# A change to a kernel

A Trainium2 kernel in raw Bass. Each change is traced through the code before it is run; then its result is given, and at the end why.

## The inputs

From the reference program:

~~~python
D_MODEL = 1024
BATCH = 1
SEQ = 512
DEPTH = 1
CTX_LEN = 256
GRID_W = 64
N_MOD = 6
POOL_WINDOWS = (2, 4, 8, 16)
N_POOL_GROUPS = len(POOL_WINDOWS)
POOL_GROUP_DIM = D_MODEL // 8
D_POOL = N_POOL_GROUPS * POOL_GROUP_DIM
HEAD_DIM = 64
N_HEADS = D_MODEL // HEAD_DIM
D_RWKV = N_HEADS * HEAD_DIM
N_DIR = 2
LORA_W = 64
LORA_A = 64
LORA_G = 128
SHORT_CONV = 3
D_CONV = 3 * D_RWKV + N_DIR * LORA_W + N_DIR * LORA_A + LORA_G
N_BRANCHES = 2
D_IN = D_POOL + D_CONV + N_BRANCHES * D_MODEL
GN_EPS = 64e-5
RMS_EPS = 1e-6
DECAY_OFFSET = 0.5
N_GROUPS = 4
EXPERTS_PER_GROUP = 8
N_EXPERTS = N_GROUPS * EXPERTS_PER_GROUP
TOP_K = 2
D_EXPERT = D_MODEL // 4
kernel_name = 'hybrid_pool_rwkv7_hmoe_dit'
_drawn_inputs = setup_inputs
def setup_inputs(seed: int = 0) -> dict:
    key = jax.random.key(seed)
    ks = iter(jax.random.split(key, 40))
    L = DEPTH
    def nrm(shape, scale):
        return jax.random.normal(next(ks), shape, jnp.float32) * scale
    conv_base = jnp.array([0.25, 0.5, 0.25], jnp.float32)[None, :, None]
    return {
        'x': nrm((BATCH, SEQ, D_MODEL), 1.0),
        'c': nrm((BATCH, D_MODEL), 1.0),
        'ctx': nrm((BATCH, CTX_LEN, D_MODEL), 1.0),
        'c_ctx': nrm((D_MODEL,), 1.0),
        'ada_w': nrm((L, D_MODEL, N_MOD * D_MODEL), 0.5 * D_MODEL ** -0.5),
        'ada_b': nrm((L, N_MOD * D_MODEL), 0.02),
        'norm_gains': 1.0 + nrm((L, 4, D_MODEL), 0.05),
        'w_in': nrm((L, D_MODEL, D_IN), D_MODEL ** -0.5),
        'conv_w': conv_base + nrm((L, SHORT_CONV, D_CONV), 0.05),
        'pool_w': nrm((L, N_POOL_GROUPS, POOL_GROUP_DIM, POOL_GROUP_DIM), POOL_GROUP_DIM ** -0.5),
        'pool_scale': 1.0 + nrm((L, D_POOL), 0.05),
        'pool_proj': nrm((L, D_POOL, D_MODEL), D_POOL ** -0.5),
        'w0': jax.random.uniform(next(ks), (L, N_DIR, D_RWKV), jnp.float32, -6.0, 0.0),
        'w2': nrm((L, N_DIR, LORA_W, D_RWKV), 0.1),
        'a0': nrm((L, N_DIR, D_RWKV), 0.5),
        'a2': nrm((L, N_DIR, LORA_A, D_RWKV), 0.1),
        'g2': nrm((L, LORA_G, D_RWKV), LORA_G ** -0.5),
        'k_k': 0.85 + nrm((L, D_RWKV), 0.05),
        'k_a': 1.0 + nrm((L, D_RWKV), 0.05),
        'r_k': nrm((L, N_HEADS, HEAD_DIM), 0.1),
        'lnx_w': 1.0 + nrm((L, D_RWKV), 0.05),
        'lnx_b': nrm((L, D_RWKV), 0.02),
        'rwkv_proj': nrm((L, D_RWKV, D_MODEL), D_RWKV ** -0.5),
        'w_out': nrm((L, D_MODEL, D_MODEL), D_MODEL ** -0.5),
        'router_group_w': nrm((L, D_MODEL, N_GROUPS), D_MODEL ** -0.5),
        'router_group_b': nrm((L, N_GROUPS), 0.01),
        'router_expert_w': nrm((L, D_MODEL, N_EXPERTS), D_MODEL ** -0.5),
        'router_expert_b': nrm((L, N_EXPERTS), 0.01),
        'expert_w_gate': nrm((L, N_EXPERTS, D_MODEL, D_EXPERT), D_MODEL ** -0.5),
        'expert_w_up': nrm((L, N_EXPERTS, D_MODEL, D_EXPERT), D_MODEL ** -0.5),
        'expert_w_down': nrm((L, N_EXPERTS, D_EXPERT, D_MODEL), D_EXPERT ** -0.5),
    }
def setup_inputs(seed=0):
    import zlib
    import numpy as np
    out = dict(_drawn_inputs(seed))
    spreads = {}
    factors = {'lnx_b': 3.52}
    for name, (base, spread) in spreads.items():
        noise = np.random.default_rng([zlib.crc32(name.encode()), seed]).standard_normal(out[name].shape)
        drawn = base * np.exp(spread * noise) if base else spread * noise
        out[name] = __import__('jax').numpy.asarray(drawn.astype(out[name].dtype))
    for name, factor in factors.items():
        out[name] = (out[name] * factor).astype(out[name].dtype)
    return out
~~~

## The kernel

This version passes the check below. Parts that the changes do not touch are left out, as marked.

~~~python
from contextlib import ExitStack
import concourse.bass as bass
import numpy as np
from concourse import mybir
F32 = mybir.dt.float32
U32 = mybir.dt.uint32
I32 = mybir.dt.int32
ALU = mybir.AluOpType
ACT = mybir.ActivationFunctionType
AX = mybir.AxisListType
ds = bass.ds
P = 128
D = 1024
KT = D // P
SEQ, CTX = 512, 256
# ... lines 16 to 22 left out
NG, EPG, NE = 4, 8, 32
FE = 256
GN_EPS, RMS_EPS = 64e-5, 1e-6
# ... lines 26 to 46 left out
    rows = SEQ // GRID_W
# ... lines 48 to 57 left out
def flat(ap, at, n):
    names = "abcdefg"[:len(ap.shape)]
    return ap.rearrange(f"{' '.join(names)} -> ({' '.join(names)})")[ds(at, n)]
class Order:
    def __init__(self, sem, names):
        self.sem, self.names = sem, names
        self.at = {n: k + 1 + len(names) for k, n in enumerate(names)}
# ... lines 65 to 74 left out
    NT, NF, H = TOK // P, 2 * D // 512, 32
    with ExitStack() as ctx:
        sb = lambda n, s, d=F32: ctx.enter_context(nc.sbuf_tensor(n, s, d))
        sem = lambda n: ctx.enter_context(nc.semaphore(n))
        xs, st = sb("x_tiles", [P, NT, D]), sb("x_stat", [P, 4, NT])
        spare = g["bonus"][:, :, :].rearrange("p k t -> p (k t)")
        xn, sq = spare[:, 0:2 * D].rearrange("p (u n) -> p u n", u=2), spare[:, 2 * D:3 * D]
        rows = spare[:, 3 * D:4 * D].rearrange("p (q n) -> p q n", q=NF // 2)
        cvec, sig, both = sb("cvec", [P, 2, KT]), sb("csig", [P, 2, KT]), sb("csilu", [P, 2, KT])
        lhs, ones, bias = sb("clhs", [P, KT, 2 * H]), sb("ones_row", [1, 2 * H]), sb("ada_bias", [1, 2 * D])
# ... lines 85 to 89 left out
        c_loaded, small = sem("c_loaded"), sem("small")
        sig_s, lhs_s, summed, meaned, root_s, normed, turned, raw_s = (sem(f"bg_{n}") for n in ("sig", "lhs", "summed", "meaned", "root", "normed", "turned", "raw"))
        mod_s, rows_s, cols_s, ready = sem("bg_mod"), sem("bg_rows"), sem("bg_cols"), sem("bg_ready")
        hT, mod = g["hT"], g["mod"]
        with nc.Block() as block:
            @block.sync
            def _(sp):
                sp.dma_start(cvec[:, :, :], I["cvecs"]).then_inc(c_loaded, 16)
                for t in range(NT):
                    src = I["ctx"][t * P:t * P + P, :] if t < CTX // P else I["x"][(t - 2) * P:(t - 1) * P, :]
                    sp.dma_start(xs[:, t, :], src).then_inc(x_loaded[t], 16)
                sp.dma_start(g["masks"][:, :, :], I["masks"]).then_inc(small, 16)
                sp.dma_start(g["chan"][:, :], I["chan"]).then_inc(small, 16)
                sp.dma_start(bias[:, :], I["ada_b"][:, 0:2 * D]).then_inc(small, 16)
                for n in range(NF):
                    sp.dma_start(w[:, n, :, :], I["ada_w"][n]).then_inc(w_loaded[n], 16)
                sp.dma_start(lr_w[:, :, :, :], I["w_lr"]).then_inc(lr_loaded, 16)
# ... lines 107 to 188 left out
        sb = lambda n, s, d=F32: ctx.enter_context(nc.sbuf_tensor(n, s, d))
        sem = lambda n: ctx.enter_context(nc.semaphore(n))
# ... lines 191 to 193 left out
        hT, xw, xa, xg, chan = g["hT"], g["xw"], g["xa"], g["xg"], g["chan"]
        with nc.Block() as block:
            @block.sync
            def _(sp):
                first_loads(sp)
            @block.tensor
            def _(pe):
                pe.wait_ge(wl, 16)
                for j in range(3):
                    for part, (a, n) in enumerate(((CTX, SEQ), (0, CTX))):
                        if j == 2 and part == 1:
                            continue
                        for k in range(KT):
                            last = pe.matmul(ps[j][part][:, 0:n], w[:, j, k, :], hT[:, k, a:a + n], start=(k == 0), stop=(k == KT - 1))
                    last.then_inc(mm, 1)
# ... lines 209 to 231 left out
            def _(act):
                act.wait_ge(cv, 1)
                for d in range(2):
                    h = slice(64 * d, 64 * d + 64)
                    act.activation(xw[h, d, :], y[h, 0, :], ACT.Tanh)
                act.wait_ge(cv, 3)
                act.activation(xg[:, :], y[:, 2, CTX:TOK], ACT.Sigmoid)
def prepare_buffers(nc, ctx):
    sb = lambda n, s: ctx.enter_context(nc.sbuf_tensor(n, s, F32))
    return sb("pr_w", [P, 2, PREPW]), sb("pr_par", [P, 2, NPAR]), [ctx.enter_context(nc.semaphore(f"pr_wl{u}")) for u in range(2)]
def prepare(nc, g, I, w, par, wload):
    with ExitStack() as ctx:
        sb = lambda n, s, d=F32: ctx.enter_context(nc.sbuf_tensor(n, s, d))
        sem = lambda n: ctx.enter_context(nc.semaphore(n))
# ... lines 246 to 264 left out
        stored = [sem("pr_st0"), sem("pr_st1")]
        vstored = sem("pr_vst")
        hT, heads = g["hT"], g["mask"]("heads")
# ... lines 268 to 275 left out
        def body(u):
            return w[:, u, :].rearrange("p (j n) -> p j n", n=P), lambda q: par[:, u, q:q + 1]
        with nc.Block() as block:
            @block.sync
            def _(sp):
# ... lines 281 to 283 left out
                NV, NO = CHUNKS * P * C, CHUNKS * P * 2 * C
                def store(m, at, at_v):
                    sp.wait_ge(dve_s, dve_o.value("conv_v", m))
                    sp.dma_start(flat(g["v_dram"], at_v, NV).rearrange("(c p t) -> p c t", c=CHUNKS, p=P),
                                 v[:, :].rearrange("p (c t) -> p c t", t=C)).then_inc(vstored, 16)
# ... lines 289 to 354 left out
            def _(act):
                act_o.start(act)
                with act.Fori(0, KT // 2) as i:
                    for u in range(2):
# ... lines 359 to 371 left out
                        def sig(name):
# ... lines 373 to 400 left out
            def _(pool):
                pool_o.start(pool)
                with pool.Fori(0, KT // 2) as i:
                    for u in range(2):
                        m = i * 2 + u
                        rate = rates[:, u, :, :]
                        pool.wait_ge(dve_s, dve_o.value("kraw", m))
                        for d in range(2):
                            pool.wait_ge(act_s, act_o.value(f"sig_a{d}", m))
                            pool.tensor_tensor(kd[:, d, :], rate[:, d, :], k_ka[:, :], ALU.mult)
                            pool.drain()
                            pool_o.done(f"kd{d}", pool.tensor_tensor(kd[:, d, :], kd[:, d, :], k_rest[:, :], ALU.add))
            @block.vector
            def _(dve):
# ... lines 415 to 417 left out
                dve.drain()
                dve.memset(reset[:, 0, :, 0:1], 0.0)
# ... lines 420 to 425 stand in the diff
                        wv, pr = body(u)
                        m = i * 2 + u
                        mreg = dve.snap(i * 2 + u)
# ... lines 429 to 469 left out
                        for d in range(2):
# ... lines 471 to 475 left out
                            dve.wait_ge(stored[d], (m + 1) * 32)
# ... lines 477 to 482 left out
def recurrence_units():
    out = []
    for i in range(-1, CHUNKS + 1):
# ... lines 486 to 490 left out
        rows_of = lambda *parts: [("Z", n, part) for part in parts] if n < CHUNKS else []
        out += front("G2") + front("Tr1") + front("Vt") + back("P")[0:1] + front("X2") + back("P")[1:2]
        out += front("G4") + front("Tr2") + back("XTr") + front("X4") + back("U")
        out += front("G8") + front("Tr4") + back("Y") + front("X8") + back("S") + rows_of(0, 1)
# ... lines 495 to 501 stand in the diff
    unit_at = {x: n for n, x in enumerate(UNITS)}
    pe_at = {x: n + 1 for n, x in enumerate(UNITS)}
# ... lines 504 to 525 left out
    with ExitStack() as ctx:
        sem = lambda nm: ctx.enter_context(nc.semaphore(nm))
        sb = lambda nm, s: ctx.enter_context(nc.sbuf_tensor(f"rc_{nm}", [P, 2] + s, F32))
# ... lines 529 to 540 left out
        def slot(stage, i, d):
            return bank[:, unit_at[(stage, i, d)] % 4, :, :]
        with nc.Block() as block:
            @block.sync
            def _(sp):
                NO, NV, NY = P * 2 * C, P * C, P * KT * C
# ... lines 547 to 555 left out
                def store(i):
                    sp.wait_ge(dve_s, dve_at[("Y", i, 1)])
                    for d in range(2):
                        at = (chunk_of(d, i) - CTX_CHUNKS) * NY
                        sp.dma_start(g["y_chunks"][d:d + 1, at:at + NY].rearrange("a (p n) -> (a p) n", p=P),
                                     yc[i % 2][:, d, :, :, :].rearrange("p q s t -> p (q s t)")).then_inc(y_stored[i % 2], 16)
# ... lines 562 to 603 left out
                def turn(stage, i, d, src, n=Q):
                    out = begin(stage, i, d)
                    for q in range(n):
                        last = pe.transpose(out[:, q // Q, q % Q * P:q % Q * P + P], src(q), g["ident"])
                    last.then_inc(pe_s, 1)
# ... lines 609 to 731 left out
            def _(act):
                for s, i, d in UNITS:
                    u = i % 2
                    src = slot(s, i, d)
                    turned = src[:, 0, :].rearrange("p (q b t) -> p q b t", q=Q, b=2)
                    if (s, i, d) in act_at or s == "P":
                        act.wait_ge(pe_s, pe_at[(s, i, d)])
                    if s == "Z":
                        w, at = 2 * C if i >= CTX_CHUNKS else C, d % 2 * Q
# ... lines 741 to 753 left out
                    elif s == "XTr":
                        act.activation(X[:, d, :, :, :], turned, ACT.Copy).then_inc(act_s, 1)
                    elif s == "U":
                        act.activation(UV[u][0:HD, d, 1::2, :, :], turned[0:HD], ACT.Copy).then_inc(act_s, 1)
                    elif s[0] == "G":
                        act.activation(G[:, d, :, :, :], src[:, :, 0:Q * C].rearrange("p s (q t) -> p s q t", q=Q), ACT.Copy).then_inc(act_s, 1)
                    elif s[0:2] == "Tr":
                        act.activation(Tt[:, d, :, :, :], turned, ACT.Copy).then_inc(act_s, 1)
            @block.gpsimd
            def _(pool):
                for i in range(CHUNKS):
                    u = i % 2
                    if i >= 2:
                        pool.wait_ge(pe_s, pe_at[("Tr16", i - 2, 1)])
                        pool.wait_ge(dve_s, dve_at[("turned", i - 2, 1)])
# ... lines 769 to 776 left out
                    for d in range(2):
                        both = g["masks"][:, MASKS.index("both") + d, :]
                        pool.wait_ge(act_s, act_at[("Z", i, 2 * d + 1)])
                        for side in range(2):
                            first = Z[u][OWN[side], d, :, side::2, 0:C]
                            pool.tensor_tensor(first, first, both[OWN[side], 0:C].unsqueeze(1).unsqueeze(1).to_broadcast([HD, 2, Q, C]), ALU.mult)
                        if i >= CTX_CHUNKS:
                            second = Z[u][:, d, :, :, C:P].rearrange("p b i t -> p (b i) t")
# ... lines 785 to 793 stand in the diff
                level = lambda b, d: mask(f"level{b}", d, C).unsqueeze(1).unsqueeze(1).to_broadcast([P, 2, Q, C]).bitcast(U32)
                dve.memset(S[:, :, :, :], 0.0)
                dve.drain().then_inc(state_s, 1)
                for s, i, d in by_dve:
                    u = i % 2
                    if s not in ("T1", "turned"):
                        dve.wait_ge(pe_s, pe_at[(s, i, d)])
                        src = slot(s, i, d)
                        by_side = src[:, :, 0:Q * C].rearrange("p k (q t) -> p k q t", q=Q)
                    if s == "T1":
# ... lines 804 to 806 left out
                        for side in range(2):
                            at = OWN[side]
# ... lines 809 to 820 left out
                    elif s == "U":
                        turned = src[:, 0, :].rearrange("p (q b t) -> p q b t", q=Q, b=2)
                        dve.tensor_copy(UV[u][HD:P, d, 0::2, :, :], turned[HD:P]).then_inc(dve_s, 1)
# ... lines 824 to 833 left out
def pool_buffers(nc, ctx):
    sb = lambda n, s: ctx.enter_context(nc.sbuf_tensor(n, s, F32))
    space = sb("pl_w_box", [P, KT * D])
    return {"w": space[:, 0:KT * 512].rearrange("p (k n) -> p k n", k=KT), "pw": sb("pl_pw", [P, 4, P]), "u": sb("pl_u", [P, SEQ // P, 512]),
            "box": space[:, KT * 512:].rearrange("p (j t n) -> p j t n", j=2, n=SEQ), "w_out": space[:, :].rearrange("p (k n) -> p k n", k=KT),
            "pw_loaded": ctx.enter_context(nc.semaphore("pl_pw_loaded")),
            "loaded": ctx.enter_context(nc.semaphore("pl_loaded")), "boxed": [ctx.enter_context(nc.semaphore(f"pl_box{j}")) for j in range(2)]}
def read_out(nc, g, I, ry, pb):
    with ExitStack() as ctx:
        sb = lambda n, s, d=F32: ctx.enter_context(nc.sbuf_tensor(n, s, d))
        sem = lambda n: ctx.enter_context(nc.semaphore(n))
# ... lines 845 to 848 left out
        sq, rs = sb("ro_sq", [P, 2, SEQ]), sb("ro_rs", [P, 4, SEQ])
# ... lines 850 to 854 left out
        loaded, y_loaded = sem("ro_loaded"), [sem(f"ro_y{k}") for k in range(2)]
        mean_s, cen_s, sq_s, var_s, rs_s, yn_s = sem("ro_means"), sem("ro_centred"), sem("ro_squared"), sem("ro_vars"), sem("ro_rstd"), sem("ro_normed")
        gate, gated = sem("ro_gates"), sem("ro_gated")
# ... lines 858 to 861 left out
            def _(sp):
                sp.dma_start(pb["w"][:, :, :], I["w_pool"]).then_inc(pb["loaded"], 16)
                sp.dma_start(g2[:, :], I["g2"]).then_inc(loaded, 16)
                for d in range(2):
                    sp.dma_start(y[:, d, :, :, :].rearrange("p c k t -> p c (k t)"),
                                 g["y_chunks"][d:d + 1, :].rearrange("a (c p n) -> (a p) c n", c=LAT_CHUNKS, p=P)).then_inc(y_loaded[d], 16)
                sp.dma_start(pb["pw"][:, :, :], I["pool_w"]).then_inc(pb["pw_loaded"], 16)
                for j in range(2):
                    sp.dma_start(pb["box"][:, j, :, :], I["pool_box"][j]).then_inc(pb["boxed"][j], 16)
# ... lines 871 to 954 left out
def pooling(nc, g, I, py, pb, next_loads):
    NT = SEQ // P
    with ExitStack() as ctx:
        sb = lambda n, s, d=F32: ctx.enter_context(nc.sbuf_tensor(n, s, d))
        sem = lambda n: ctx.enter_context(nc.semaphore(n))
# ... lines 960 to 965 left out
            def _(sp):
                for j in (2, 3):
                    sp.wait_ge(d_ps, j - 1)
                    sp.dma_start(box[:, j % 2, :, :], I["pool_box"][j]).then_inc(boxed[j % 2], 16)
                next_loads(sp)
# ... lines 971 to 985 left out
            def _(dve):
                for j in range(4):
                    dve.wait_ge(d_ps, j + 1)
                    dve.tensor_copy(diff[:, j, :], ps[4 + j][:, :]).then_inc(d_sb, 1)
            @block.scalar
            def _(act):
                for j in range(4):
                    act.wait_ge(y_ps, j + 1)
                    act.activation(py[:, j, :], ps[j][:, :], ACT.Copy, scale=g["chan"][:, 41 + j:42 + j])
MG = 2 * KT + 4 + KT
def merge_buffers(nc, ctx):
    return ctx.enter_context(nc.sbuf_tensor("mg_w", [P, 2, MG, P], F32)), [ctx.enter_context(nc.semaphore(f"mg_loaded{u}")) for u in range(2)]
def merge(nc, g, I, py, ry, merged, w, loaded, next_loads):
    NR, HK = 4 * D // 512, KT // 2
    with ExitStack() as ctx:
        sb = lambda n, s, d=F32: ctx.enter_context(nc.sbuf_tensor(n, s, d))
        sem = lambda n: ctx.enter_context(nc.semaphore(n))
        sig = sb("mg_sig", [P, 2, 2, SEQ])
        acc, brow = sb("mg_acc", [P, 2, 512]), sb("mg_brow", [1, 2, 512])
# ... lines 1005 to 1010 left out
        hT = g["hT"]
        with nc.Block() as block:
            @block.sync
            def _(sp):
# ... lines 1015 to 1018 left out
                for m in range(KT):
# ... lines 1020 to 1027 left out
                    if m + 2 < KT:
                        sp.wait_ge(made["rp"], m + 1)
                        sp.dma_start(w[:, m % 2, :, :], I["w_merge"][m + 2].rearrange("p (m n) -> p m n", m=MG)).then_inc(loaded[m % 2], 16)
# ... lines 1031 to 1035 left out
            def _(pe):
                def rest(n, bank):
                    pe.wait_ge(half_read, 2 * n + 2)
                    pe.matmul(bank[0:32, :], g["mask"]("ones")[:, 0:32], acc[:, n % 2, :], start=True, stop=True).then_inc(row_s, 1)
                for m in range(KT):
                    u = m % 2
                    pe.wait_ge(loaded[u], (m // 2 + 1) * 16)
# ... lines 1043 to 1046 left out
                    for j, (name, w0, n, src) in enumerate((("gp", 0, KT, None), ("gr", KT, KT, None), ("pp", 2 * KT, 4, py), ("rp", 2 * KT + 4, KT, ry))):
# ... lines 1048 to 1050 left out
                        for k in range(n):
                            rhs = hT[:, k, CTX:TOK] if src is None else src[:, k, :]
                            last = pe.matmul(ps[u][j][:, :], w[:, u, w0 + k, :], rhs, start=(k == 0), stop=(k == n - 1))
# ... lines 1054 to 1059 stand in the diff
                    u = m % 2
                    if m >= 2:
                        act.wait_ge(merged_s, m - 1)
                    for k, name in enumerate(("gp", "gr")):
                        act.wait_ge(made[name], m + 1)
                        act.activation(sig[:, u, k, :], ps[u][k][:, :], ACT.Sigmoid).then_inc(opened, 1)
# ... lines 1066 to 1095 left out
def project_out(nc, g, I, merged, x1, logits, w, w_loaded):
    NT = SEQ // P
    with ExitStack() as ctx:
        sb = lambda n, s, d=F32: ctx.enter_context(nc.sbuf_tensor(n, s, d))
        sem = lambda n: ctx.enter_context(nc.semaphore(n))
        rows = sb("po_rows", [P, 3, D])
        gains = sb("po_gains", [P, 2, D])
        rw, rb = sb("po_rw", [P, KT, 36]), sb("po_rb", [1, 36])
        sq = sb("po_sq", [P, D])
        f = sb("po_f", [P, 2, D])
        fT = sb("po_fT", [P, 2, KT, P])
        st = sb("po_st", [P, NT, 8])
# ... lines 1108 to 1110 left out
        loaded, xload = sem("po_loaded"), sem("po_x")
# ... lines 1112 to 1140 left out
                def turn(t):
                    pe.wait_ge(dve_f, t + 1)
                    if t:
                        pe.wait_ge(act_fT, t)
                    for k in range(KT):
                        last = pe.transpose(pt[:, k, :], f[:, t % 2, k * P:k * P + P], g["ident"])
                    last.then_inc(pe_t, 1)
# ... lines 1148 to 1207 left out
PAIRS = NE // 2
FIXED, BIG, ROW_BLOCK = 6, 96, 32
HALF = (NE - FIXED) // 2
SPILL = 16
TILES = PAIRS + SPILL
WSLOTS = 6
EXPERT_W = KT * 2 * FE + 2 * D
def route(nc, g, I, logits, R, w, wl):
    NT, NR = SEQ // P, NE - FIXED
    with ExitStack() as ctx:
        sb = lambda n, s, d=F32: ctx.enter_context(nc.sbuf_tensor(n, s, d))
        sem = lambda n: ctx.enter_context(nc.semaphore(n))
# ... lines 1220 to 1231 left out
        tokid, slot, tile_n, at = sb("rt_tokid", [P, 2, NT]), sb("rt_slot", [P, 2, NT]), sb("rt_tile_n", [P, 2 * NT, 1]), sb("rt_at", [P, 2 * NT])
# ... lines 1233 to 1244 left out
        with nc.Block() as block:
            @block.sync
            def _(sp):
                for u in range(WSLOTS):
                    load_expert(sp, I, w, wl, u, u * P * EXPERT_W)
# ... lines 1250 to 1265 left out
            def _(act):
                act.wait_ge(ex, 1)
                act.activation(eg[:, :, :], tg[:, :, :], ACT.Exp).then_inc(ex_done, 1)
                act.wait_ge(ex, 2)
                act.activation(e2[:, :, :], mb[:, :, :], ACT.Exp).then_inc(ex_done, 1)
# ... lines 1271 to 1284 left out
            def _(dve):
# ... lines 1286 to 1384 left out
                dve.tensor_copy(R["tok"][:, :], pt[:, :])
                dve.tensor_copy(R["slot"][:, :, :], slot[:, :, :])
                tt(cmp_spill, incl[:, :].unsqueeze(1).to_broadcast([P, SPILL, NE]), spill_n[:, :].unsqueeze(2).to_broadcast([P, SPILL, NE]), ALU.is_le)
                red(ovq[:, :].unsqueeze(2), cmp_spill, ALU.add)
                ts(ovq[:, :], ovq[:, :], float(NE - 1), None, ALU.min)
                dve.tensor_copy(R["spill_expert"][:, :], ovq[:, :])
                dve.tensor_copy(R["spill_tiles"][:, :], incl[:, NE - 1:NE])
def expert_weights(nc, ctx):
    w = ctx.enter_context(nc.sbuf_tensor("ex_w", [P, WSLOTS, EXPERT_W], F32))
# ... lines 1394 to 1400 stand in the diff
        spare = g["bonus"][:, :, :].rearrange("p k t -> p (k t)")
        xe, y = (spare[:, a * 2 * D:(a + 1) * 2 * D].rearrange("p (v n) -> p v n", v=2) for a in range(2))
        xT = g["hT"][:, :, :].rearrange("p k t -> p (k t)")[:, SEQ * KT:SEQ * KT + 2 * D].rearrange("p (v k n) -> p v k n", v=2, k=KT)
        idx = sb("ex_idx", [P, 1, 1], U32)
        sg = sb("ex_sig", [P, 2, FE])
        h = sb("ex_h", [P, 2, FE])
        hT = sb("ex_hT", [P, 2, 2, P])
        p_x = ctx.enter_context(nc.psum_tensor("ex_px", [P, KT, P], F32))
        p_gu = [ctx.enter_context(nc.psum_tensor(f"ex_pgu{u}", [P, 2 * FE], F32)) for u in range(2)]
        p_h = [ctx.enter_context(nc.psum_tensor(f"ex_ph{u}", [P, 2, P], F32)) for u in range(2)]
        p_y = ctx.enter_context(nc.psum_tensor("ex_py", [P, D], F32))
# ... lines 1412 to 1417 stand in the diff
            a, b = 2 * p % WSLOTS, (2 * p + 1) % WSLOTS
            first = (P // 2 if 2 * p < FIXED else BIG) // ROW_BLOCK
            return a, b, [a] * first + [b] * (len(BLOCKS) - first)
        def gather(pool, v, list_):
            return pool.indirect_dma_start(out=xe[:, v, :], out_offset=None, in_=g["f_dram"],
                                           in_offset=bass.IndirectOffsetOnAxis(ap=list_, axis=0))
        def turn(pe, v):
            for k in range(KT):
                last = pe.transpose(p_x[:, k, :], xe[:, v, k * P:k * P + P], g["ident"])
            return last
        def turn_h(pe, v):
            for k in range(2):
                last = pe.transpose(p_h[v][:, k, :], h[:, v, k * P:k * P + P], g["ident"])
            return last
        def copy_xT(act, v):
# ... lines 1433 to 1450 stand in the diff
                for p in range(FIXED // 2, PAIRS):
                    r = p - FIXED // 2
                    sp.wait_ge(s["down"], r + 1)
# ... lines 1454 to 1459 stand in the diff
                    if p >= 2:
                        pool.wait_ge(s["turned"], p - 1)
# ... lines 1462 to 1475 stand in the diff
                    pe.wait_ge(g["gathered"][p % 2], (p // 2 + 1) * 16)
                    turn(pe, p % 2).then_inc(s["turned"], 1)
                def gate_up(p):
                    v = p % 2
                    a, b, place = places(p)
                    pe.wait_ge(s["xT"], p + 1)
                    for u, n in ((a, 2 * p), (b, 2 * p + 1)):
                        pe.wait_ge(wl[u], (n // WSLOTS + 1) * 16)
                    for k in range(KT):
                        for rows, u in zip(BLOCKS, place):
                            last = pe.matmul(p_gu[v][rows, :], xT[:, v, k, rows], up(u)[:, k, :], start=(k == 0), stop=(k == KT - 1))
                    last.then_inc(s["gu"], 1)
                def turn_hidden(p):
                    pe.wait_ge(s["h"], p + 1)
                    turn_h(pe, p % 2).then_inc(s["hturned"], 1)
                def down(p):
                    v = p % 2
                    pe.wait_ge(s["hT"], p + 1)
                    if p:
                        pe.wait_ge(s["y"], p)
                    for q in range(2):
                        for k in range(2):
                            for rows, u in zip(BLOCKS, places(p)[2]):
                                last = pe.matmul(p_y[rows, q * 512:q * 512 + 512], hT[:, v, k, rows], dn(u)[:, k, q * 512:q * 512 + 512], start=(k == 0), stop=(k == 1))
                    last.then_inc(s["down"], 1)
                turn_tokens(0)
                gate_up(0)
                turn_tokens(1)
                turn_hidden(0)
                for p in range(PAIRS):
                    if p + 1 < PAIRS:
                        gate_up(p + 1)
                    if p + 2 < PAIRS:
                        turn_tokens(p + 2)
# ... lines 1510 to 1515 stand in the diff
                    act.wait_ge(s["turned"], p + 1)
                    copy_xT(act, p % 2).then_inc(s["xT"], 1)
                def sig(p):
                    act.wait_ge(s["gu"], p + 1)
                    sigmoid(act, p % 2).then_inc(s["sig"], 1)
                xt(0)
                sig(0)
                xt(1)
                for p in range(PAIRS):
                    if p + 1 < PAIRS:
                        sig(p + 1)
                    if p + 2 < PAIRS:
                        xt(p + 2)
# ... lines 1529 to 1535 stand in the diff
                    dve.wait_ge(s["sig"], p + 1)
                    hidden(dve, p % 2).then_inc(s["h"], 1)
                make_h(0)
                for p in range(PAIRS):
                    dve.wait_ge(s["hturned"], p + 1)
# ... lines 1541 to 1674 stand in the diff
    out = {}
    cols = lambda v: v.reshape(-1, P).T
# ... lines 1677 to 1711 left out
    gu = np.concatenate([L["expert_w_gate"], L["expert_w_up"]], 2).reshape(NE, KT, P, 2 * FE).transpose(0, 2, 1, 3).reshape(NE, P, -1)
    dn = L["expert_w_down"].reshape(NE, 2, P, D).transpose(0, 2, 1, 3).reshape(NE, P, -1)
    out["w_experts"] = np.concatenate([gu, dn], 2)
    return {k: np.ascontiguousarray(v) for k, v in out.items()}
def program(nc, I, out):
    with ExitStack() as ctx:
        sb = lambda n, s, d=F32: ctx.enter_context(nc.sbuf_tensor(n, s, d))
# ... lines 1719 to 1722 left out
        g["noted"] = {e: ctx.enter_context(nc.semaphore(f"noted_{e}")) for e in ("dve", "pool", "sp")}
# ... lines 1724 to 1730 left out
        g["hT"] = sb("hT", [P, KT, TOK])
# ... lines 1732 to 1734 left out
        g["small"] = sb("small_sb", [P, 4])
# ... lines 1736 to 1740 left out
        g["y_set"] = ctx.enter_context(nc.semaphore("y_set"))
        with ExitStack() as inner:
            g["xw"] = inner.enter_context(nc.sbuf_tensor("xw_sb", [P, 2, TOK], F32))
            g["xa"] = inner.enter_context(nc.sbuf_tensor("xa_sb", [P, 2, TOK], F32))
# ... lines 1745 to 1749 left out
            with ExitStack() as low:
                lr_w, lr_loaded = low.enter_context(nc.sbuf_tensor("lr_w", [P, 3, KT, P], F32)), low.enter_context(nc.semaphore("lr_loaded"))
# ... lines 1752 to 1754 left out
        x1 = g["hT"][:, :, :].rearrange("p k t -> p (k t)")[:, 0:SEQ * KT].rearrange("p (t e) -> p t e", e=D)
# ... lines 1756 to 1762 stand in the diff
            py = msb("pool_y", [P, 4, SEQ])
# ... lines 1764 to 1768 left out
            w_out, w_out_loaded = pb["w_out"], mixers.enter_context(nc.semaphore("w_out_loaded"))
# ... lines 1770 to 1772 left out
            project_out(nc, g, I, merged, x1, logits, w_out, w_out_loaded)
        R = {"slot": sb("slot", [P, 2, SEQ // P], U32), "gate": sb("gate", [P, 2, SEQ // P]), "tok": sb("tok", [P, TILES], U32),
             "order": sb("order", [P, NE - FIXED], I32),
             "spill_expert": sb("spill_expert", [P, SPILL], I32), "spill_tiles": sb("spill_tiles", [P, 1], I32)}
        with ExitStack() as inner:
# ... lines 1778 to 1785 stand in the diff
    nc = bacc.Bacc("TRN2", target_bir_lowering=False, num_devices=1)
    arrays = {f"in_{k}": v for k, v in layout(inputs).items()}
    aps = {k[3:]: nc.dram_tensor(k, v.shape, mybir.dt.from_np(v.dtype), kind="ExternalInput").ap() for k, v in arrays.items()}
    out = nc.dram_tensor("out", (1, SEQ, D), F32, kind="ExternalOutput").ap()
# ... lines 1790 to 1792 left out
~~~

## The check

Each version is built for the chip and then run in the instruction-level simulator with its race detector on. The run must end, and the outputs must be finite and agree with the reference within bounds. A version can fail by a data race, a semaphore race, a deadlock, NaN or inf, wrong values, a read of memory that it has not written, or a refusal by the build. The simulator fills memory that was never written with NaN and refuses most reads of bytes that still belong to an earlier tile.

## Change 1, to the kernel above

~~~diff
--- before.py
+++ after.py
@@ -420,6 +420,7 @@
                 dve.memset(reset[:, 1, :, C - 1:C], 0.0)
                 dve.drain()
                 dve.memset(g["small"][:, 0:1], GN_EPS)
+                dve.memset(g["small"][:, 1:2], RMS_EPS)
                 dve.tensor_scalar(g["mean_w"], g["mask"]("heads"), 1.0 / HD, None, ALU.mult)
                 with dve.Fori(0, KT // 2) as i:
                     for u in range(2):
@@ -495,7 +496,7 @@
         out += front("G16") + front("Tr8") + rows_of(2) + front("X16") + rows_of(3)
         out += front("G32") + front("Tr16") + ahead("BKt") + front("X32")
     return out
-def recurrence(nc, g, I):
+def recurrence(nc, g):
     Q = KT // 2
     OWN = (slice(0, HD), slice(HD, P))
     UNITS = recurrence_units()
@@ -785,9 +786,6 @@
                             pool.drain()
                             pool.tensor_tensor(second, second, both[:, C:P].unsqueeze(1).to_broadcast([P, 2 * KT, C]), ALU.mult)
                         pool.drain().then_inc(masked_s, 1)
-                    if i < SPILL * P // SEQ:
-                        at = PAIRS * P + i * SEQ
-                        pool.dma_start(g["y_dram"][at:at + SEQ, :], I["x"]).then_inc(g["y_set"], 16)
             @block.vector
             def _(dve):
                 mask = lambda nm, d, w: g["masks"][:, MASKS.index(nm) + d, 0:w]
@@ -1054,6 +1052,10 @@
                         last.then_inc(made[name], 1)
                 pe.wait_ge(merged_s, KT - 1)
                 rest(KT - 1, ps[0][0])
+            @block.gpsimd
+            def _(pool):
+                for at in range(PAIRS * P, TILES * P, SEQ):
+                    pool.dma_start(g["y_dram"][at:at + SEQ, :], I["x"]).then_inc(g["y_set"], 16)
             @block.scalar
             def _(act):
                 for m in range(KT):
@@ -1394,7 +1396,8 @@
     return w, [ctx.enter_context(nc.semaphore(f"ex_w{u}")) for u in range(WSLOTS)]
 def load_expert(sp, I, w, wl, u, at):
     sp.dma_start(w[:, u, :], flat(I["w_experts"], at, P * EXPERT_W).rearrange("(p n) -> p n", p=P)).then_inc(wl[u], 16)
-def experts(nc, g, I, R, w, wl):
+def experts(nc, g, I, R, w, wl, x1, out):
+    NT = SEQ // P
     with ExitStack() as ctx:
         sb = lambda n, s, d=F32: ctx.enter_context(nc.sbuf_tensor(n, s, d))
         sem = lambda n: ctx.enter_context(nc.semaphore(n))
@@ -1412,6 +1415,13 @@
         NWE, NYE = P * EXPERT_W, P * D
         up = lambda u: w[:, u, 0:KT * 2 * FE].rearrange("p (k n) -> p k n", k=KT)
         dn = lambda u: w[:, u, KT * 2 * FE:].rearrange("p (k n) -> p k n", k=2)
+        tail = w[:, 2:6, :].rearrange("p u n -> p (u n)")
+        part = lambda at, n: tail[:, at * D:(at + n) * D]
+        gt, gain = part(0, 1), part(1, 1)
+        got = part(2, 2 * NT).rearrange("p (t j n) -> p t j n", t=NT, j=2)
+        sq, acc = part(10, 1), part(12, NT).rearrange("p (t n) -> p t n", t=NT)
+        y_spill = got[:, 0, 0, :]
+        st = sb("cb_st", [P, NT, 4])
         steps = ("turned", "xT", "gu", "sig", "h", "hturned", "hT", "down", "y")
         BLOCKS = [slice(b * ROW_BLOCK, (b + 1) * ROW_BLOCK) for b in range(P // ROW_BLOCK)]
         def places(p):
@@ -1433,18 +1443,37 @@
             return act.activation(xT[:, v, :, :], p_x[:, :, :], ACT.Copy)
         def sigmoid(act, v):
             return act.activation(sg[:, v, :], p_gu[v][:, 0:FE], ACT.Sigmoid)
-        def copy_y(act, v):
-            return act.activation(y[:, v, :], p_y[:, :], ACT.Copy)
+        def copy_y(act, to):
+            return act.activation(to, p_y[:, :], ACT.Copy)
         def hidden(dve, v):
             dve.tensor_tensor(sg[:, v, :], sg[:, v, :], p_gu[v][:, 0:FE], ALU.mult)
             dve.drain()
             return dve.tensor_tensor(h[:, v, :], sg[:, v, :], p_gu[v][:, FE:2 * FE], ALU.mult)
         def copy_hT(dve, v):
             return dve.tensor_copy(hT[:, v, :, :], p_h[v][:, :, :])
-        def store(eng, v, at, sem_):
-            eng.dma_start(flat(g["y_dram"], at, NYE).rearrange("(p n) -> p n", p=P), y[:, v, :]).then_inc(sem_, 16)
+        def store(eng, rows, at, sem_):
+            eng.dma_start(flat(g["y_dram"], at, NYE).rearrange("(p n) -> p n", p=P), rows).then_inc(sem_, 16)
         s = {n: sem(f"ex_{n}") for n in steps}
         yst = [sem(f"ex_y{v}_stored") for v in range(2)]
+        def gate_up_one(pe):
+            for k in range(KT):
+                last = pe.matmul(p_gu[0][:, :], xT[:, 0, k, :], up(0)[:, k, :], start=(k == 0), stop=(k == KT - 1))
+            return last
+        def down_one(pe):
+            for q in range(2):
+                for k in range(2):
+                    last = pe.matmul(p_y[:, q * 512:q * 512 + 512], hT[:, 0, k, :], dn(0)[:, k, q * 512:q * 512 + 512], start=(k == 0), stop=(k == 1))
+            return last
+        o = {n: sem(f"sp_{n}") for n in ("idx",) + steps}
+        spilled = sem("sp_spilled")
+        loaded, gathered, stored = sem("sp_w"), sem("sp_gathered"), sem("sp_stored")
+        def spill(eng, body):
+            count = eng.value_load(R["spill_tiles"][0:1, 0:1], min_val=0, max_val=SPILL)
+            with eng.Fori(0, SPILL) as i:
+                with eng.If(count > i):
+                    body(i)
+        vec_loaded, gath, combined = sem("cb_loaded"), [sem(f"cb_g{t}") for t in range(NT)], sem("cb_stored")
+        scaled_s, acc_s, root_s, normed_s, out_s = (sem(f"cb_{n}") for n in ("scaled", "acc", "root", "normed", "out"))
         with nc.Block() as block:
             @block.sync
             def _(sp):
@@ -1454,6 +1483,28 @@
                     for place, rank in zip(places(p), (r, NE - FIXED - 1 - r)):
                         e = sp.value_load(R["order"][0:1, rank:rank + 1], min_val=0, max_val=NE - 1)
                         load_expert(sp, I, w, wl, place, sp.snap(e * NWE))
+                sp.wait_ge(s["down"], PAIRS - 2)
+                sp.dma_start(gt, g["mod_rows"][:, 3 * D:4 * D].to_broadcast([P, D])).then_inc(vec_loaded, 16)
+                sp.dma_start(gain, I["gains"][2:3, :].to_broadcast([P, D])).then_inc(vec_loaded, 16)
+                sp.wait_ge(g["y_set"], SPILL * P // SEQ * 16)
+                sp.sem_inc(o["down"], 1)
+                def body(i):
+                    sp.wait_ge(s["down"], PAIRS)
+                    e = sp.value_load(R["spill_expert"][0:1, ds(i, 1)], min_val=0, max_val=NE - 1)
+                    at = sp.snap(e * NWE)
+                    at_y = sp.snap(i * NYE + PAIRS * NYE)
+                    sp.wait_ge(o["down"], i + 1)
+                    load_expert(sp, I, w, [loaded], 0, at)
+                    sp.wait_ge(o["y"], i + 1)
+                    store(sp, y_spill, at_y, stored)
+                    sp.wait_ge(stored, i * 16 + 16)
+                    sp.sem_inc(g["noted"]["sp"], 1)
+                spill(sp, body)
+                sp.sem_inc(spilled, 1)
+                for t in range(NT):
+                    sp.wait_ge(out_s, t + 1)
+                    sp.dma_start(out[0, t * P:t * P + P, :], acc[:, t, :]).then_inc(combined, 16)
+                sp.wait_ge(combined, NT * 16)
             @block.gpsimd
             def _(pool):
                 def fetch(p):
@@ -1462,14 +1513,36 @@
                     gather(pool, p % 2, R["tok"][:, p:p + 1]).then_inc(g["gathered"][p % 2], 16)
                 for p in range(3):
                     fetch(p)
-                for p in range(PAIRS):
+                def keep(p):
+                    pool.wait_ge(s["y"], p + 1)
+                    store(pool, y[:, p % 2, :], p * NYE, yst[p % 2])
+                for p in range(PAIRS - 2):
                     if p + 3 < PAIRS:
                         fetch(p + 3)
-                    pool.wait_ge(s["y"], p + 1)
-                    store(pool, p % 2, p * NYE, yst[p % 2])
+                    keep(p)
+                pool.sem_inc(o["turned"], 1)
+                def body(i):
+                    tile = pool.snap(i + PAIRS)
+                    pool.wait_ge(s["turned"], PAIRS)
+                    pool.wait_ge(o["turned"], i + 1)
+                    pool.sem_inc(g["noted"]["pool"], 1)
+                    pool.tensor_copy(idx[:, 0, :], R["tok"][:, ds(tile, 1)]).then_inc(o["idx"], 1)
+                    pool.wait_ge(o["idx"], i + 1)
+                    pool.sem_inc(g["noted"]["pool"], 1)
+                    gather(pool, 0, idx[:, 0, 0:1]).then_inc(gathered, 16)
+                spill(pool, body)
+                keep(PAIRS - 2)
+                keep(PAIRS - 1)
                 for v in range(2):
                     pool.wait_ge(yst[v], PAIRS // 2 * 16)
-                pool.wait_ge(g["y_set"], SPILL * P // SEQ * 16)
+                pool.wait_ge(spilled, 1)
+                for t in range(NT):
+                    for j in range(2):
+                        pool.indirect_dma_start(out=got[:, t, j, :], out_offset=None, in_=g["y_dram"],
+                                                in_offset=bass.IndirectOffsetOnAxis(ap=R["slot"][:, j, t:t + 1], axis=0)).then_inc(gath[t], 16)
+                for t in range(NT - 1):
+                    pool.wait_ge(normed_s, t + 1)
+                    pool.tensor_tensor(acc[:, t, :], acc[:, t, :], x1[:, t, :], ALU.add).then_inc(out_s, 1)
             @block.tensor
             def _(pe):
                 def turn_tokens(p):
@@ -1510,6 +1583,18 @@
                     down(p)
                     if p + 1 < PAIRS:
                         turn_hidden(p + 1)
+                def body(i):
+                    pe.wait_ge(gathered, (i + 1) * 16)
+                    turn(pe, 0).then_inc(o["turned"], 1)
+                    pe.wait_ge(loaded, (i + 1) * 16)
+                    pe.wait_ge(o["xT"], i + 1)
+                    gate_up_one(pe).then_inc(o["gu"], 1)
+                    pe.wait_ge(o["h"], i + 1)
+                    turn_h(pe, 0).then_inc(o["hturned"], 1)
+                    pe.wait_ge(o["hT"], i + 1)
+                    pe.wait_ge(s["y"], PAIRS)
+                    down_one(pe).then_inc(o["down"], 1)
+                spill(pe, body)
             @block.scalar
             def _(act):
                 def xt(p):
@@ -1529,7 +1614,28 @@
                     act.wait_ge(s["down"], p + 1)
                     if p >= 2:
                         act.wait_ge(yst[p % 2], p // 2 * 16)
-                    copy_y(act, p % 2).then_inc(s["y"], 1)
+                    copy_y(act, y[:, p % 2, :]).then_inc(s["y"], 1)
+                def body(i):
+                    act.wait_ge(o["turned"], i + 2)
+                    copy_xT(act, 0).then_inc(o["xT"], 1)
+                    act.wait_ge(o["gu"], i + 1)
+                    sigmoid(act, 0).then_inc(o["sig"], 1)
+                    act.wait_ge(o["down"], i + 2)
+                    copy_y(act, y_spill).then_inc(o["y"], 1)
+                spill(act, body)
+                def scale(t):
+                    act.wait_ge(gath[t], 32)
+                    act.activation(got[:, t, 0, :], got[:, t, 0, :], ACT.Copy, scale=R["gate"][:, 0, t:t + 1]).then_inc(scaled_s, 1)
+                def root(t):
+                    act.wait_ge(acc_s, t + 1)
+                    act.activation(sq, acc[:, t, :], ACT.Square, accum_out=st[:, t, 0:1])
+                    act.drain()
+                    act.activation(st[:, t, 1:2], st[:, t, 0:1], ACT.Sqrt, scale=1.0 / D, bias=g["small"][:, 1:2]).then_inc(root_s, 1)
+                scale(0)
+                for t in range(NT):
+                    if t + 1 < NT:
+                        scale(t + 1)
+                    root(t)
             @block.vector
             def _(dve):
                 def make_h(p):
@@ -1541,134 +1647,28 @@
                     copy_hT(dve, p % 2).then_inc(s["hT"], 1)
                     if p + 1 < PAIRS:
                         make_h(p + 1)
-        steps = ("idx",) + steps
-        def gate_up(pe, u, v):
-            for k in range(KT):
-                last = pe.matmul(p_gu[v][:, :], xT[:, v, k, :], up(u)[:, k, :], start=(k == 0), stop=(k == KT - 1))
-            return last
-        def down(pe, u, v):
-            for q in range(2):
-                for k in range(2):
-                    last = pe.matmul(p_y[:, q * 512:q * 512 + 512], hT[:, v, k, :], dn(u)[:, k, q * 512:q * 512 + 512], start=(k == 0), stop=(k == 1))
-            return last
-        s = {n: sem(f"sp_{n}") for n in steps}
-        loaded, gathered, stored = sem("sp_w"), sem("sp_gathered"), sem("sp_stored")
-        def spill(eng, body):
-            count = eng.value_load(R["spill_tiles"][0:1, 0:1], min_val=0, max_val=SPILL)
-            with eng.Fori(0, SPILL) as i:
-                with eng.If(count > i):
-                    body(i)
-        with nc.Block() as block:
-            @block.sync
-            def _(sp):
-                sp.sem_inc(s["down"], 1)
                 def body(i):
-                    e = sp.value_load(R["spill_expert"][0:1, ds(i, 1)], min_val=0, max_val=NE - 1)
-                    at = sp.snap(e * NWE)
-                    at_y = sp.snap(i * NYE + PAIRS * NYE)
-                    sp.wait_ge(s["down"], i + 1)
-                    load_expert(sp, I, w, [loaded], 0, at)
-                    sp.wait_ge(s["y"], i + 1)
-                    store(sp, 0, at_y, stored)
-                    sp.wait_ge(stored, i * 16 + 16)
-                    sp.sem_inc(g["noted"]["sp"], 1)
-                spill(sp, body)
-            @block.gpsimd
-            def _(pool):
-                pool.sem_inc(s["turned"], 1)
-                def body(i):
-                    tile = pool.snap(i + PAIRS)
-                    pool.wait_ge(s["turned"], i + 1)
-                    pool.sem_inc(g["noted"]["pool"], 1)
-                    pool.tensor_copy(idx[:, 0, :], R["tok"][:, ds(tile, 1)]).then_inc(s["idx"], 1)
-                    pool.wait_ge(s["idx"], i + 1)
-                    pool.sem_inc(g["noted"]["pool"], 1)
-                    gather(pool, 0, idx[:, 0, 0:1]).then_inc(gathered, 16)
-                spill(pool, body)
-            @block.tensor
-            def _(pe):
-                def body(i):
-                    pe.wait_ge(gathered, (i + 1) * 16)
-                    turn(pe, 0).then_inc(s["turned"], 1)
-                    pe.wait_ge(loaded, (i + 1) * 16)
-                    pe.wait_ge(s["xT"], i + 1)
-                    gate_up(pe, 0, 0).then_inc(s["gu"], 1)
-                    pe.wait_ge(s["h"], i + 1)
-                    turn_h(pe, 0).then_inc(s["hturned"], 1)
-                    pe.wait_ge(s["hT"], i + 1)
-                    down(pe, 0, 0).then_inc(s["down"], 1)
-                spill(pe, body)
-            @block.scalar
-            def _(act):
-                def body(i):
-                    act.wait_ge(s["turned"], i + 2)
-                    copy_xT(act, 0).then_inc(s["xT"], 1)
-                    act.wait_ge(s["gu"], i + 1)
-                    sigmoid(act, 0).then_inc(s["sig"], 1)
-                    act.wait_ge(s["down"], i + 2)
-                    copy_y(act, 0).then_inc(s["y"], 1)
-                spill(act, body)
-            @block.vector
-            def _(dve):
-                def body(i):
-                    dve.wait_ge(s["sig"], i + 1)
-                    hidden(dve, 0).then_inc(s["h"], 1)
-                    dve.wait_ge(s["hturned"], i + 1)
-                    copy_hT(dve, 0).then_inc(s["hT"], 1)
+                    dve.wait_ge(o["sig"], i + 1)
+                    hidden(dve, 0).then_inc(o["h"], 1)
+                    dve.wait_ge(o["hturned"], i + 1)
+                    copy_hT(dve, 0).then_inc(o["hT"], 1)
                 spill(dve, body)
-def combine(nc, g, I, R, x1, out):
-    NT = SEQ // P
-    with ExitStack() as ctx:
-        sb = lambda n, s, d=F32: ctx.enter_context(nc.sbuf_tensor(n, s, d))
-        sem = lambda n: ctx.enter_context(nc.semaphore(n))
-        rows = sb("cb_rows", [P, NT, 2, D])
-        gt, gain = sb("cb_gt", [P, D]), sb("cb_gain", [P, D])
-        acc = sb("cb_acc", [P, NT, D])
-        sq = sb("cb_sq", [P, D])
-        st = sb("cb_st", [P, NT, 4])
-        loaded, gath = sem("cb_loaded"), [sem(f"cb_g{t}") for t in range(NT)]
-        acc_s, sum_s, mean_s, root_s, out_s, stored = sem("cb_acc_s"), sem("cb_sum"), sem("cb_mean"), sem("cb_root"), sem("cb_out"), sem("cb_stored")
-        with nc.Block() as block:
-            @block.gpsimd
-            def _(pool):
+                dve.wait_ge(vec_loaded, 32)
+                dve.tensor_tensor(gt, gt, gain, ALU.mult)
+                def add(t):
+                    dve.wait_ge(scaled_s, t + 1)
+                    dve.wait_ge(gath[t], 32)
+                    dve.scalar_tensor_tensor(out=acc[:, t, :], in0=got[:, t, 1, :], scalar=R["gate"][:, 1, t:t + 1], in1=got[:, t, 0, :], op0=ALU.mult, op1=ALU.add).then_inc(acc_s, 1)
+                add(0)
                 for t in range(NT):
-                    for j in range(2):
-                        pool.indirect_dma_start(out=rows[:, t, j, :], out_offset=None, in_=g["y_dram"],
-                                                in_offset=bass.IndirectOffsetOnAxis(ap=R["slot"][:, j, t:t + 1], axis=0)).then_inc(gath[t], 16)
-            @block.sync
-            def _(sp):
-                sp.dma_start(gt[:, :], g["mod_rows"][:, 3 * D:4 * D].to_broadcast([P, D])).then_inc(loaded, 16)
-                sp.dma_start(gain[:, :], I["gains"][2:3, :].to_broadcast([P, D])).then_inc(loaded, 16)
-                for t in range(NT):
-                    sp.wait_ge(out_s, t + 1)
-                    sp.dma_start(out[0, t * P:t * P + P, :], acc[:, t, :]).then_inc(stored, 16)
-                sp.wait_ge(stored, NT * 16)
-            @block.scalar
-            def _(act):
-                for t in range(NT):
-                    act.wait_ge(acc_s, t + 1)
-                    act.activation(sq[:, :], acc[:, t, :], ACT.Square, accum_out=st[:, t, 0:1])
-                    act.drain().then_inc(sum_s, 1)
-                    act.wait_ge(mean_s, t + 1)
-                    act.activation(st[:, t, 2:3], st[:, t, 1:2], ACT.Sqrt).then_inc(root_s, 1)
-            @block.vector
-            def _(dve):
-                dve.wait_ge(loaded, 32)
-                dve.tensor_tensor(gt[:, :], gt[:, :], gain[:, :], ALU.mult)
-                for t in range(NT):
-                    dve.wait_ge(gath[t], 32)
-                    dve.tensor_scalar(rows[:, t, 0, :], rows[:, t, 0, :], R["gate"][:, 0, t:t + 1], None, ALU.mult)
+                    if t + 1 < NT:
+                        add(t + 1)
+                    dve.wait_ge(root_s, t + 1)
+                    dve.reciprocal(st[:, t, 2:3], st[:, t, 1:2])
                     dve.drain()
-                    dve.scalar_tensor_tensor(out=acc[:, t, :], in0=rows[:, t, 1, :], scalar=R["gate"][:, 1, t:t + 1], in1=rows[:, t, 0, :], op0=ALU.mult, op1=ALU.add).then_inc(acc_s, 1)
-                for t in range(NT):
-                    dve.wait_ge(sum_s, t + 1)
-                    dve.tensor_scalar(st[:, t, 1:2], st[:, t, 0:1], 1.0 / D, RMS_EPS, ALU.mult, ALU.add).then_inc(mean_s, 1)
-                    dve.wait_ge(root_s, t + 1)
-                    dve.reciprocal(st[:, t, 3:4], st[:, t, 2:3])
-                    dve.drain()
-                    dve.scalar_tensor_tensor(out=acc[:, t, :], in0=acc[:, t, :], scalar=st[:, t, 3:4], in1=gt[:, :], op0=ALU.mult, op1=ALU.mult)
-                    dve.drain()
-                    dve.tensor_tensor(acc[:, t, :], acc[:, t, :], x1[:, t, :], ALU.add).then_inc(out_s, 1)
+                    dve.scalar_tensor_tensor(out=acc[:, t, :], in0=acc[:, t, :], scalar=st[:, t, 2:3], in1=gt, op0=ALU.mult, op1=ALU.mult).then_inc(normed_s, 1)
+                dve.drain()
+                dve.tensor_tensor(acc[:, NT - 1, :], acc[:, NT - 1, :], x1[:, NT - 1, :], ALU.add).then_inc(out_s, 1)
 def layout(a):
     a = {k: np.asarray(v) for k, v in a.items()}
     L = {k: (v[0] if k not in ("x", "ctx", "c", "c_ctx") else v) for k, v in a.items()}
@@ -1756,7 +1756,7 @@
         logits = sb("logits", [P, SEQ // P, 36])
         with ExitStack() as mixers:
             msb = lambda n, s: mixers.enter_context(nc.sbuf_tensor(n, s, F32))
-            recurrence(nc, g, I)
+            recurrence(nc, g)
             ry, merged = msb("rwkv_y", [P, KT, SEQ]), msb("merged", [P, KT, SEQ])
             pb = pool_buffers(nc, mixers)
             read_out(nc, g, I, ry, pb)
@@ -1778,8 +1778,7 @@
             w, wl = expert_weights(nc, inner)
             route(nc, g, I, logits, R, w, wl)
             g["gathered"] = [inner.enter_context(nc.semaphore(f"ex_gathered{v}")) for v in range(2)]
-            experts(nc, g, I, R, w, wl)
-        combine(nc, g, I, R, x1, out)
+            experts(nc, g, I, R, w, wl, x1, out)
 def kernel(**inputs):
     import concourse.bacc as bacc
     from concourse.bass_utils import run_bass_kernel_spmd
~~~

### Trace

1. Hunks in order.
- `prepare`: a DVE memset of `g["small"][:, 1:2]` to RMS_EPS.
- `recurrence`: loses `I` and its pool DMAs into `y_dram`; its call follows.
- `merge`: a gpsimd body issues those DMAs, semaphore `y_set`.
- `experts`: gains `x1, out`. `tail` reuses weight slots 2 to 5 for `gt`, `gain`, `got`, `sq`, `acc`, `y_spill`. `copy_y` and `store` take rows.
- The spill block is folded into the main block with semaphores `o[...]` and `spilled`. PE, ACT, DVE and sp each run it after the pairs, pool before `keep(14)` and `keep(15)`.
- `combine` is folded in: semaphores `vec_loaded`, `gath`, `scaled_s`, `acc_s`, `root_s`, `normed_s`, `out_s`, `combined`. Part of the last add moves to pool.

2. `small[:, 1:2]`. It is written in `prepare`, an earlier block, and read as the Sqrt bias in `root`. `[P, 1]` pointer biases are legal on ScalarE. Sqrt(scale·sum + bias) with scale 1/D equals the former mean plus eps. Whether unprinted lines use column 1 cannot be seen.

3. `y_set`. `range(2048, 4096, 512)` gives 4 DMAs of 16, total 64; sp waits for `SPILL * P // SEQ * 16` = 4·16 = 64 before `sp.sem_inc(o["down"], 1)`. Spill stores follow on sp. The final pool gathers wait for `spilled`, which sp increments after that wait. Closed for both readers.

4. Do tail buffers overlap live weights? EXPERT_W = 8·512 + 2048 = 6144 = 6·D. Slot 2 is units 0 to 5, slot 3 is 6 to 11, slot 4 is 12 to 17. `gt` and `gain` are units 0 and 1, `got` is 2 to 9, `sq` 10, `acc` 12 to 15. Pair 13 uses slots 26%6=2 and 3; pair 14 uses 4 and 5; pair 15 uses 0 and 1. sp waits `s["down"]` ≥ 14, so pair 13 is finished before `gt` is loaded. `acc` (slot 4) is first written after `gath[0]`, which follows `yst` ≥ 128 on both parities, hence `s["y"]` ≥ 16 and down(15). Closed.

5. Spill against pairs 14 and 15. Slot 0 is loaded after `sp.wait_ge(s["down"], PAIRS)`. `xe[:, 0]` is gathered after `s["turned"]` ≥ 16. `p_x` is rewritten after gate_up(15) waited for `xT` 16. `p_gu[0]` follows turn_hidden(15), which waited for `h` 16. `p_h[0]` follows down(15), which waited for `hT` 16. `p_y` has `pe.wait_ge(s["y"], PAIRS)`. `xT[:, 0]` is rewritten after the spill turn, and the skill page on TensorE states that matmuls complete in program order, so gate_up(14) has read it. Closed.

6. Does postponing `keep(14)` and `keep(15)` block ACT? copy_y(14) waits `yst[0]` ≥ 112, given by stores 0,2,...,12 (7·16). copy_y(15) waits `yst[1]` ≥ 112, stores 1,...,13. Both precede the spill, since the loop runs p = 0 to 13. Fetch(15) is issued at p = 12. No cycle appears. The `y` buffers are not touched by the spill, because it writes `y_spill`.

7. Spill trips. Trip 0: pool supplies turned = 1, gathers, PE makes it 2, ACT waits for 2. Down begins at 1 from sp, PE makes it 2, ACT copies, sp stores. Trip 7: PE waits `loaded` ≥ 128, issued by sp only after store 6 reached `stored` ≥ 112, so `y_spill` is free when ACT overwrites it. Trip 15, if run, has the same form. The two increments of `o["turned"]` come from different engines, but PE's first needs `gathered`, issued after pool waited for its own; the same holds for `o["down"]` through `loaded`. With zero trips, `spilled` still rises. Closed.

8. Gathers and scaling. Each `gath[t]` collects two DMAs and is only waited for at its full 32. ACT scales `got[:, t, 0]`, increments `scaled_s`, and DVE `add(t)` waits for t+1. `y_spill` shares `got[:, 0, 0]`, whose store was waited for before `spilled`. Closed.

9. Norm chain. ACT: Square, drain, Sqrt, `root_s`. DVE waits `root_s` ≥ t+1, reciprocal, drain, then scales `acc[t]` in place and increments `normed_s`. `gt` was written before several operations and a drain. The Square read of `acc[t]` finished before that write. Closed.

10. Last add. Pool, for t = 0, 1, 2: `pool.wait_ge(normed_s, t + 1)` then the add with `.then_inc(out_s, 1)`. DVE, after its loop: `dve.drain()` and the add for t = 3, also `.then_inc(out_s, 1)`. sp: `sp.wait_ge(out_s, t + 1)` then stores `acc[:, t, :]`. Can DVE's increment arrive before one of pool's? DVE's chain waits only on `scaled_s`, `gath`, `root_s`; none depends on pool's adds. `dve.drain()` covers DVE alone. The operands differ (`acc[:, 3]`), so no data dependence links them.

11. Follow it. Pool completes t = 0 and t = 1, giving out_s = 2. Pool is in the t = 2 add; DVE finishes norm(3), drains and adds t = 3, giving out_s = 3. sp's wait for 3 passes and the DMA reads `acc[:, 2, :]` while pool writes it. In the extreme, pool lags wholly and DVE's increment meets the wait for 1. The Trainium skill gives about 4497 ns for a 2048-element two-input add on GPSIMD against 2293 ns on VectorE, so the overtaking is not far-fetched, and nothing forbids it. Each of sp's waits for 1, 2 and 3 can be met by either engine's increment.

12. In the former code all four increments were DVE's, in order, so a count named a tile. The split between two engines ends that. At the wait for 4 all have arrived, so only the first three are ambiguous.

13. Weighing. Steps 2 to 9 yield no fault in the printed lines. Step 11 gives a wait that increments from pool and DVE can both meet without order; the stale read of `acc` is its consequence and depends on timing, while the semaphore ambiguity is structural on every schedule. The forecast is a semaphore race on `out_s`.

Verdict before the run: it fails with a semaphore race (chance of passing: 4 in 100).

### Result

The version failed with a semaphore race.

~~~text
SemaphoreRace: DVE (I-14875) increments semaphore 254:cb_out from 3 to 4 and is not ordered after SP (I-13284)'s wait for it >= 1, which can be met by Pool (I-13454) (incremented it to 1) and also by this update: on hardware the wait may pass after either.
~~~

## Trying a fix

Step 11 found it: Pool (I-13454) takes `cb_out` to 1, but DVE (I-14875), here from 3 to 4, could equally meet SP (I-13284)'s wait for 1. The last tile needs a DVE-only count; a fifth increment on `normed_s` supplies it without another semaphore.

~~~diff
--- before.py
+++ after.py
@@ -1503,5 +1503,8 @@
                 sp.sem_inc(spilled, 1)
                 for t in range(NT):
-                    sp.wait_ge(out_s, t + 1)
+                    if t + 1 < NT:
+                        sp.wait_ge(out_s, t + 1)
+                    else:
+                        sp.wait_ge(normed_s, NT + 1)
                     sp.dma_start(out[0, t * P:t * P + P, :], acc[:, t, :]).then_inc(combined, 16)
                 sp.wait_ge(combined, NT * 16)
@@ -1669,5 +1672,5 @@
                     dve.scalar_tensor_tensor(out=acc[:, t, :], in0=acc[:, t, :], scalar=st[:, t, 2:3], in1=gt, op0=ALU.mult, op1=ALU.mult).then_inc(normed_s, 1)
                 dve.drain()
-                dve.tensor_tensor(acc[:, NT - 1, :], acc[:, NT - 1, :], x1[:, NT - 1, :], ALU.add).then_inc(out_s, 1)
+                dve.tensor_tensor(acc[:, NT - 1, :], acc[:, NT - 1, :], x1[:, NT - 1, :], ALU.add).then_inc(normed_s, 1)
 def layout(a):
     a = {k: np.asarray(v) for k, v in a.items()}
~~~

`out_s` now has three increments, all from pool, for sp's waits 1 to 3. `normed_s` has five, all from DVE: four norms, then the last add, which alone brings it to sp's wait for 5. Pool's waits 1 to 3 count earlier DVE increments, so the fifth is ordered after those. No wait needs a missing increment. The remaining risk is a second fault in the folded blocks that the first report hid. Chance of passing: 88 in 100.

The patched version passed the check.

The run confirms that the check passes with `out_s` incremented by Pool alone and `normed_s` by DVE alone; the patched version was not run on a chip. The patch cures the fault. It adds no wait to DVE or Pool and gives up no overlap: the add for `NT - 1` stays on DVE beside Pool's three. The second fault that the forecast allowed for did not appear. The two edits were tested only together.

## Why change 1 failed

For a wait for at least a count, an increment that the wait did not count is safe when it is ordered after the wait, or after the increments that the wait counted. The message applies this rule to a pair that has neither order. Before the change, DVE made all four increments, in the order of the tiles, so each uncounted one came after the counted ones.

A chip could be harmed: the Trainium skill's overview says engines run independently and synchronize only through semaphores, so an output tile could miss its residual. Not run.

The trace in hindsight. The forecast was right. Steps 10 and 11 decided it, and the patched version bears them out. Step 10 is false where it says "DVE's chain waits only on `scaled_s`, `gath`, `root_s`": the code also has `dve.wait_ge(vec_loaded, 32)`, which does not depend on Pool's adds either, so the finding stands. The counts recheck: `y_set` 64, `yst` 112 and 128, `stored` 112 after store 6, and 6144 = 6·1024. The patched version keeps the accesses of steps 3 to 9, and the checker accepted those that the run executed. Step 2 leaves unprinted uses of `small` column 1 open.

To carry over. When part of a loop's work moves to another engine, list every engine that increments the semaphore whose count a consumer reads as a tile number. If two do, check for each wait that every increment it does not count is ordered after that wait, or after the increments that it counted; either order is enough.
